# A change to a kernel

A Trainium2 kernel in raw Bass. Each change is traced through the code before it is run; then its result is given, and at the end why.

## The inputs

From the reference program:

~~~python
D_MODEL = 1024
BATCH = 1
SEQ = 256
DEPTH = 1
CTX_LEN = 256
GRID_W = 64
D_MIX = D_MODEL
HEAD_DIM = 64
D_POOL = D_MIX // 4
D_RWKV = (D_MIX - D_POOL) // 2
D_HGRN = D_MIX - D_POOL - D_RWKV
POOL_WINDOWS = (2, 4, 8, 16)
N_POOL_GROUPS = len(POOL_WINDOWS)
POOL_GROUP = D_POOL // N_POOL_GROUPS
H_RWKV = D_RWKV // HEAD_DIM
H_HGRN = D_HGRN // HEAD_DIM
LORA_W = 64
LORA_A = 64
N_DIR = 2
HGRN_CHUNK = 32
D_RWKV_IN = 3 * D_RWKV + N_DIR * (LORA_W + LORA_A)
D_IN = D_POOL + D_RWKV_IN + 2 * D_HGRN + N_DIR * D_HGRN + D_MIX
ALPHA = float((2 * DEPTH) ** 0.25)
BETA = float((8 * DEPTH) ** -0.25)
LN_EPS = 1e-5
GN_EPS = 64e-5
RMS_EPS = 1e-6
DEPTH_2 = 2
SB_HEADS = 8
FOX_HEADS = 8
DSA_HEADS = 8
DSA_KV_HEADS = 2
DSA_GROUP = DSA_HEADS // DSA_KV_HEADS
IDX_HEADS = 4
IDX_DIM = 64
BRANCH_WIDTH = SB_HEADS * HEAD_DIM
N_BRANCH = 3
D_FF = 4 * D_MODEL
ROPE_THETA = 500000.0
ROT_DIM = HEAD_DIM // 4
Q_BLOCK = 128
TOPK_MAX = 256
NORM_EPS = 1e-6
COL_TOTAL = sum(COL_SIZES)
def setup_inputs(seed=0):
    out = dict(first_inputs(seed))
    for name, value in second_inputs(seed + 1).items():
        if name != "x":
            out[name + "_2"] = value
    return out
def setup_inputs(seed=0):
    import zlib
    import numpy as np
    out = dict(_drawn_inputs(seed))
    spreads = {}
    factors = {'rwkv_a0': 4.52,
     'rwkv_gn_g': 3.821,
     'rwkv_gn_b': 5.895,
     'hgrn_norm_g': 3.7,
     'g_final_2': 7.443,
     'pool_scale': 3.165}
    for name, (base, spread) in spreads.items():
        noise = np.random.default_rng([zlib.crc32(name.encode()), seed]).standard_normal(out[name].shape)
        drawn = base * np.exp(spread * noise) if base else spread * noise
        out[name] = jnp.asarray(drawn.astype(out[name].dtype))
    for name, factor in factors.items():
        out[name] = (out[name] * factor).astype(out[name].dtype)
    return out
~~~

## The kernel

This version passes the check below. Parts that the changes do not touch are left out, as marked.

~~~python
import collections
import math
from contextlib import ExitStack
import numpy as np
import concourse.bass as bass
from concourse import mybir
F32 = mybir.dt.float32
I32 = mybir.dt.int32
ALU = mybir.AluOpType
ACT = mybir.ActivationFunctionType
AX = mybir.AxisListType.X
P = 128
D = 1024
KT = D // P
T = 256
HALF = 64
MODC = 3 * D
N_RW = 384
JT = N_RW // P
# ... lines 20 to 26 left out
DECAY = float(np.exp(-0.5))
# ... lines 28 to 107 left out
class Banks:
    def __init__(self, sem, name, plan, loops=0, first=0, banks=NB):
        self.plan, self.loops, self.first, self.banks = plan, loops, first, banks
        self.filled = sem(name + "_filled")
        self.emptied = {"A": sem(name + "_emptied_act"), "D": sem(name + "_emptied_dve")}
# ... lines 113 to 116 left out
    def bank(self, g):
        return self.first + self.at[g] % self.banks
    def _full(self, g):
        return sum(1 for x, _ in self.plan[:self.at[g] + 1] if x)
# ... lines 121 to 125 left out
            sem, n = (self.filled, self.n_filled) if which == "P" else (self.emptied[which], self.n_emptied[which])
            eng.sem_inc(sem, n)
    def wait_filled(self, eng, g, it=0, before=0):
        n = self._full(g) + (0 if before or not self.loops else self.n_filled)
        eng.wait_ge(self.filled, it * self.n_filled + n)
# ... lines 131 to 135 left out
        k, before = self.at[g] - self.banks, 0
# ... lines 137 to 148 left out
class Pool:
    def __init__(self, sem, name, plan, first, banks):
        self.filled = sem(name + "_filled")
        self.emptied = {"A": sem(name + "_emptied_act"), "D": sem(name + "_emptied_dve")}
        self.first, self.at, self.fill, self.empty, self.before = first, {}, {}, {}, {}
# ... lines 154 to 162 left out
    def bank(self, g):
        return self.first + self.at[g]
    def wait_filled(self, eng, g):
        eng.wait_ge(self.filled, self.fill[g])
# ... lines 167 to 179 left out
def order_of_streams():
    turns, steps = list(TAIL), []
    for j in range(JT):
        more = j + 1 < JT
        turns += list("SSS" + "ILHIHILHIHILHIHL")
        if more:
            n = "N" if j else ""
            turns += list(f"IEQ{n}IEQ{n}IEQ{n}IEIEQ{n}EQ{n}IEQ{n}" + "CECHCHECHCHECHCHC" + "Y")
        else:
            turns += list("IQNIQNIQNIQNQNIQNIM" + "CMCMCMCMCMCMCMCM" + "YMNNMNMNNMMMMN")
    met = collections.Counter()
    for x in turns:
        n = len(GROUPS[x])
        steps.append((x, met[x] // n, met[x] % n))
        met[x] += 1
    for x in GROUPS:
        assert met[x] == (1 if x in "TM" else JT) * len(GROUPS[x]), (x, met[x])
    return steps
def run_streams(**streams):
    for x, _, _ in order_of_streams():
        next(streams[x])
    for x in streams.values():
        assert next(x, None) is None
PRODUCTS_FIRST = (1, 6, 7, 5, 2, 3, 4)
PRODUCTS_IN_STEPS = (PRODUCTS_FIRST[0:2], PRODUCTS_FIRST[2:4], PRODUCTS_FIRST[4:6], PRODUCTS_FIRST[6:7])
# ... lines 205 to 211 stand in the diff
          [(f"{x}{d}", e, 2) for d in range(2) for x, e in (("up", "D"), ("low", "A"))], [(f"t0{d}", "A", 1) for d in range(2)]],
    "L": [[(f"lk{d}", "D", 2)] for d in range(2)] + [[(f"akb{d}", "D", 2)] for d in range(2)],
    "I": [x for l in range(1, 7) for x in ([(f"i{l}{d}", "A", 1) for d in range(2)],
                                           [(f"{y}{l}{d}", "D", 1) for d in range(2) for y in ("xt" if l < 6 else "x")])],
    "C": [x for c in range(4) for x in ([(f"rhs{c}{d}", "A", 1) for d in range(2)],
                                        [(f"{y}{c}{d}", "A" if y == "u" else "D", 1) for y in ("us" if c < 3 else "u") for d in range(2)])],
    "Y": [[("y", "D", 1)]],
    "Q": [[], [], [("osq", "A", 1)], [], [], []],
    "N": [[("yc", "D", 1)], [], [("yvar", "A", 1)], [], [], []],
    "M": [[]] * 16,
    "H": [[("itok", "A", 2)], [("diag", "D", 2)], [("lev0", "D", 2)], [("ktok", "A", 1), ("lev1", "D", 2)], [("lev2", "D", 2)],
          [("state", "D", 1), ("lev3", "D", 2)], [("lev4", "D", 2)], [("lev5", "D", 2)], [("lev6", "D", 2)], [("cross", "A", 2)], [], [("o", "D", 1)]],
}
def pool_of(x, j, k):
    if x in "YN" and j == JT - 1:
        return "rwkv"
    if x == "S":
# ... lines 229 to 235 stand in the diff
              + [("colsA", "D"), ("colsB", "D"), ("modT", "D")] + [(f"u{t}", "D") for t in range(4)]
              + [(f"u_{m}", "D") for m in PRODUCTS_FIRST] + [(f"u{t}", "D") for t in range(8, 11)])
PLAN_TOKENS = [(f"xt{k}", "AD"[k % 2], 1) for k in range(KT)]
PLAN_READ = [("lnsum", "D"), ("lnvar", "A")]
# ... lines 240 to 248 left out
def plan_layer():
    p = [("ss1", "A", 1), ("qc0", "A", 1), ("qc1", "A", 1), ("kc", "A", 1), ("qi", "A", 1), ("vc", "A", 1), ("ki", "A", 1), ("wi", "D", 1),
         ("fl", "A", 1)]
    p += [("rqc0", "D", 1), ("rqc1", "D", 1), ("rkc", "D", 1), ("rqi", "D", 1), ("rki", "D", 1)]
    for x in HEAD_PARTS:
        if x == "va":
            p += [(f"dot{n}", "A", 2) for n in range(2)]
        p += [(f"{x}_{m}", "A" if m == 1 else "D", 1) for m in HEAD_PRODUCTS]
    for i in range(len(PAIRS) + 1):
        if i < len(PAIRS):
            p += [(f"z{i}", "A" if PAIRS[i][0] == "A" else "D", 2)]
            p += [(f"gl{i // 2}_{m}", "A" if m == 1 else "D", 1) for m in GATE_STEPS[i % 2][0]]
        if i:
            p += [(f"wT{i - 1}", "A", 2)]
# ... lines 263 to 272 left out
    def wait_filled(self, eng, g, l):
        Pool.wait_filled(self, eng, (g, l))
# ... lines 275 to 278 left out
    def bank(self, g, l):
        return Pool.bank(self, (g, l))
# ... lines 281 to 285 left out
def build(nc, a, out, first=True, second=True, dump=None):
    ctx = ExitStack()
    with ctx:
        sems = {}
        def sem(name):
            if name not in sems:
                sems[name] = ctx.enter_context(nc.semaphore(name))
            return sems[name]
        arena = ctx.enter_context(nc.sbuf_tensor("arena", [P, 207 * 256], F32))
# ... lines 295 to 315 left out
        def eps(x):
            return epsc[:, EPS.index(x):EPS.index(x) + 1]
        def cst(name):
            o, n, of_layers = CONST[name]
            return (const2 if of_layers else const)[:, o:o + n]
# ... lines 321 to 324 left out
        us = take(11 * 512, (11, 512))
# ... lines 326 to 330 left out
        rc = take(JT * 5, (JT, 5))
# ... lines 332 to 342 left out
        dmid, nmid, ecol = take(8, (2, 4)), take(8, (2, 4)), take(16, (2, 2, 4))
# ... lines 344 to 347 left out
        hz = take(6 * 512, (6, 512))
        safe = top[0]
        pl = take(2 * T, (2, T))
        kn, rn = take(512), take(512)
        bt = take(2 * T, (2, T))
        px = take(2 * 512, (2, 512))
# ... lines 354 to 378 left out
        sw, la, cl, km = [slots[1][:, n * 1024:(n + 1) * 1024].rearrange("p (d t) -> p d t", d=2) for n in range(4)]
        nd, n6, xh, xth = [slots[0][:, n * 1024:(n + 1) * 1024].rearrange("p (d u t) -> p d u t", d=2, t=HALF) for n in range(4)]
        xf, lkm = [slots[2][:, n * 2048:(n + 1) * 2048].rearrange("p (d u t) -> p d u t", d=2, t=P) for n in range(2)]
# ... lines 382 to 471 left out
        tl = Pool(sem, "tail", plan_of("tail"), 0, 4)
        rw = Pool(sem, "rwkv", plan_of("rwkv"), 0, 4)
        ep = Pool(sem, "prepare", plan_of("prepare"), 4, 2)
# ... lines 475 to 485 left out
        def bank(b, g, l=None):
            return psum[:, b.bank(g) if l is None else b.bank(g, l), :]
# ... lines 488 to 495 left out
        HALVES = [slice(0, HALF), slice(HALF, P)]
# ... lines 497 to 509 left out
            return w[:, 0:half, 0:T], w[:, 0:half, T:512], w[:, half:KT, 0:T], w[:, half:KT, T:512]
        def token_halves(x, n=P):
            return x[:, 0:half, 0:n], x[:, 0:half, n:2 * n], x[:, half:KT, 0:n], x[:, half:KT, n:2 * n]
        def head_quarters(x, dst):
# ... lines 514 to 519 stand in the diff
        block = ctx.enter_context(nc.Block())
        @block.sync
        def _(sp):
            sp.dma_start(const[:, 0:FIRST_CONST], a["const"][:, 0:FIRST_CONST]).then_inc(s_const, 16)
            for n, (w, c0, c1, s) in enumerate(FIRST):
                if USERS_BEFORE[n]:
                    sp.wait_ge(s_used, USERS_BEFORE[n])
                if n == 2:
                    for i, name in enumerate(("ctx", "x")):
                        sp.dma_start(x4[:, 2 * i:2 * i + 2, :], a[name][0].rearrange("(m p) d -> p m d", p=P)).then_inc(sem("x_landed"), 16)
                if n == 6:
                    sp.dma_start(const[:, FIRST_CONST:], a["const"][:, FIRST_CONST:]).then_inc(s_tables, 16)
                if n == 15:
                    ep.wait_filled(sp, f"btok1_{JT - 1}")
# ... lines 534 to 539 stand in the diff
                    sp.dma_start(ring[:, s, 0:k0, 0:c1 - c0], rows_of(a[w][0], 0, k0, c0, c1)).then_inc(sem("first_half_landed"), 16)
                sp.dma_start(ring[:, s, k0:KT, 0:c1 - c0], rows_of(a[w][0], k0, KT, c0, c1)).then_inc(s_slot[s], 16)
            def chunk(l, i, pieces):
                n = len(FIRST) + i
                if l == 0 and i < SLOTS:
                    sp.wait_ge(s_used, USERS_BEFORE[n])
                    if i == 0:
                        rw.wait_emptied(sp, f"u31_{JT - 1}")
                        rw.wait_filled(sp, f"y_{JT - 1}")
                else:
                    before, end = divmod(l * LAYER_CHUNKS + i - SLOTS, LAYER_CHUNKS)
                    if CHUNK_ENDS[end]:
                        ly.wait_filled(sp, CHUNK_ENDS[end], before)
                    else:
                        sp.wait_ge(sem("down_read"), 6 * before + (end - 28 - (end > 31)) + 1)
                for dst, src in pieces:
                    sp.dma_start(dst, src).then_inc(s_slot[n % SLOTS], 16)
# ... lines 557 to 560 left out
            if second:
                for l in range(LAYERS):
                    for i, pieces in enumerate(LAYER_IN):
# ... lines 564 to 580 left out
                ly.wait_filled(sp, "up1", LAYERS - 1)
                sp.dma_start(gfb, a["g_final_2"].unsqueeze(0).to_broadcast([P, D])).then_inc(sem("final_gain_landed"), 16)
            if dump:
                sp.wait_ge(sem("finished"), 1)
                views = dict(vars_of())
                for name in dump:
                    sp.dma_start(a[name], views[name]).then_inc(s_out, 16)
                sp.wait_ge(s_out, 16 * len(dump))
            else:
                for m in range(2):
                    for n in range(2):
                        en.wait_emptied(sp, f"fin{m}{n}")
                        sp.dma_start(out[0, m * P:(m + 1) * P, n * 512:(n + 1) * 512], fin[:, m, n * 512:(n + 1) * 512]).then_inc(s_out, 16)
                sp.wait_ge(s_out, 64)
        @block.gpsimd
        def _(gp):
# ... lines 597 to 608 left out
            gp.drain()
# ... lines 610 to 613 left out
            if first:
# ... lines 615 to 618 left out
                gp.drain()
                gp.tensor_tensor(t2, x22, t1, ALU.subtract)
                gp.tensor_tensor(t3, x22, x12, ALU.subtract)
                gp.drain()
                gp.tensor_tensor(t4, t2, x21, ALU.subtract)
                gp.drain().then_inc(sem("first_tokens_summed"), 1)
                for i, n in enumerate(FIRST_BY_SEVEN):
# ... lines 626 to 629 left out
                    gp.drain()
                    gp.tensor_tensor(s2, s1, w11, ALU.subtract)
                    gp.tensor_tensor(w21, w11, w21, ALU.subtract)
                    gp.drain().then_inc(sem("first_weights_summed"), 1)
                    gp.tensor_tensor(s4, w12, s2, ALU.subtract)
                    gp.drain().then_inc(sem("first_weights_summed"), 1)
                gp.wait_ge(s_used, 15)
                for x in (lkm, akb, xf, acc):
                    gp.memset(x, 0.0)
                gp.drain().then_inc(sem("zeroed"), 1)
# ... lines 640 to 645 stand in the diff
                        ly.wait_emptied(gp, "br23", l - 1)
                    for i in range(len(HEAD_PARTS)):
                        n = len(FIRST) + 3 + i
# ... lines 649 to 654 left out
                        gp.drain()
                        gp.tensor_tensor(s2, s1, w11, ALU.subtract)
                        gp.tensor_tensor(w21, w11, w21, ALU.subtract)
                        gp.drain().then_inc(sem("head_weights_summed"), 1)
                        gp.tensor_tensor(s4, w12, s2, ALU.subtract)
                        gp.drain().then_inc(sem("head_weights_summed"), 1)
                    for c in range(GATES):
# ... lines 662 to 671 left out
                        gp.drain()
# ... lines 673 to 675 left out
                        gp.drain().then_inc(sem("gate_weights_summed"), 1)
# ... lines 677 to 682 left out
                        gp.drain().then_inc(sem("gate_weights_summed"), 1)
        def norm_sum(pe, take_bank, b, g, ready, l):
            v = take_bank(b, g, l)
            for k in range(KT):
                pe.wait_ge(sem(ready), l * KT + k + 1)
                mm = pe.matmul(v[:, 0:T], cst("ones"), sq[:, k, :], start=k == 0, stop=k == KT - 1)
# ... lines 689 to 698 left out
        def prepare_tensor(pe, j, take_bank, turn):
            for x, w, src in (("w", wup, us[:, 9, :]), ("a", aup, us[:, 10, :])):
                if x == "w" and j == 0:
                    pe.wait_ge(sem("tanh_ready"), 1)
                bs = [take_bank(ep, f"{x}{d}_{j}") for d in range(2)]
                for d, r in enumerate(HALVES):
# ... lines 705 to 712 stand in the diff
            pe.wait_ge(sem("e_bonus"), j + 1)
            b = take_bank(ep, f"bonus_{j}")
            for d in range(2):
                mm = pe.matmul(b[:, 0:T], cst("blocks"), bt[:, d, :], start=d == 0, stop=d == 1)
            mm.then_inc(ep.filled, 1)
            yield
            yield
        def score_tensor(pe, j, take_bank, turn):
            b = take_bank(ep, f"vtok_{j}")
            for c in range(4):
                mm = turn(b[:, c * P:(c + 1) * P], us[:, j + 6, c * P:(c + 1) * P])
            mm.then_inc(ep.filled, 1)
            for d in range(2):
                pe.wait_ge(sem("e_keys"), 2 * j + d + 1)
                for g, src in (("ktok", km), ("btok", la)):
                    b = take_bank(ep, f"{g}{d}_{j}")
                    for c in range(4):
                        mm = turn(b[:, c * P:(c + 1) * P], src[:, d, c * P:(c + 1) * P])
                    mm.then_inc(ep.filled, 1)
            yield
            if j == 0:
                tl.wait_all(pe)
            for d in range(2):
# ... lines 736 to 738 left out
                for c in range(4):
                    for h, m in ((0, 0), (1, 1), (0, 1), (1, 0)):
                        r, q = HALVES[h], slice(c * P + m * HALF, c * P + (m + 1) * HALF)
                        mm = pe.matmul(b[HALVES[m], h, c * HALF:(c + 1) * HALF], la[r, d, q], px[r, d, q], start=True, stop=True)
# ... lines 743 to 790 left out
        def inverse_tensor(pe, j, take_bank, turn):
            for l in range(1, 7):
# ... lines 793 to 803 left out
                for d in range(2):
# ... lines 805 to 811 left out
                    else:
                        corner_units(pe, b, xth[:, d], HALVES[d], wh[:, d], HALVES[d])
                yield
        def chain_tensor(pe, j, take_bank, turn):
            ident = cst("ident")
            for c in range(4):
                for d in range(2):
                    n = seq_chunk(c, d)
                    if c == 0 and d == 0:
                        ep.wait_emptied(pe, f"vtok_{j}")
                        rw.wait_emptied(pe, f"lk1_{j}")
                    b = take_bank(rw, f"rhs{c}{d}_{j}")
                    for h, r in enumerate(HALVES):
                        mm = pe.matmul(b[:, r], lkm[:, d, 4 * h + n, :], vt[:, n, r], start=h == 0, stop=c == 0 and h == 1,
                                       skip_group_check=True)
                    if c:
                        rw.wait_emptied(pe, f"s{c - 1}{d}_{j}")
                        mm = pe.matmul(b[:, 0:P], px[:, d, n * P:(n + 1) * P], rs[:, d, (c - 1) % 2, :], start=False, stop=True,
                                       skip_group_check=True)
                    mm.then_inc(rw.filled, 1)
                yield
                for d in range(2):
# ... lines 834 to 839 stand in the diff
                        mm = pe.matmul(u[:, r], xf[:, d, 4 * h + n, :], rh[:, d, r], start=True, stop=True)
                    mm.then_inc(rw.filled, 1)
                if c < 3:
                    for d in range(2):
                        n = seq_chunk(c, d)
                        if c == 0:
                            ep.wait_emptied(pe, f"btok{d}_{j}")
# ... lines 847 to 853 left out
        def read_tensor(pe, j, take_bank, turn):
# ... lines 855 to 857 left out
            for d in range(2):
                rw.wait_emptied(pe, f"u3{d}_{j}")
                for c in (2, 3):
# ... lines 861 to 865 left out
                    for m, right in ((q, vt[:, n, :]), (2 + q, ru[:, d, c % 2, :])):
                        for h, r in enumerate(HALVES):
# ... lines 868 to 871 left out
        def rwkv_out_tensor(pe, j, take_bank, turn):
            of, pool = y_pool(j), norm_pool(j)
            of.wait_emptied(pe, f"y_{j}")
            pe.matmul(take_bank(pool, f"yc_{j}")[:, 0:T], cst("centre"), yacc[:, j, :], start=True, stop=True).then_inc(pool.filled, 1)
# ... lines 876 to 879 left out
            pe.matmul(b[:, 0:T], cst("blocks"), yacc[:, j, :], start=True, stop=True).then_inc(pool.filled, 1)
# ... lines 881 to 884 left out
        def hgrn_out_tensor(pe, j, take_bank, turn):
# ... lines 886 to 889 left out
            pe.matmul(b[:, 0:T], cst("blocks"), us[:, j, 0:T], start=True, stop=True).then_inc(hg.filled, 1)
# ... lines 891 to 894 left out
        def mixed_out_tensor(pe):
            for n in range(4):
                if n % 2 == 0:
                    w = use_chunk(pe, 15 + n // 2)
                if n == 0:
                    for b in (ep, hg):
                        b.wait_all(pe)
                    pe.wait_ge(sem("o_mixed"), JT)
                    pe.wait_ge(sem("y_mixed"), JT - 1)
# ... lines 904 to 1001 left out
        def layer_tensor(pe, l, take_bank, turn):
# ... lines 1003 to 1051 left out
            for g, of, src in (("rqc0", "qc0", qc[:, 0:2]), ("rqc1", "qc1", qc[:, 2:4]), ("rkc", "kc", kc), ("rqi", "qi", qi)):
                ly.wait_emptied(pe, of, l)
                b = take_bank(ly, g, l)
                pe.matmul(b, cst("rot"), src.rearrange("p a t -> p (a t)"), start=True, stop=True).then_inc(ly.filled, 1)
            ly.wait_emptied(pe, "ki", l)
            b = take_bank(ly, "rki", l)
            pe.matmul(b[:, 0:T], cst("rot"), ki, start=True, stop=True).then_inc(ly.filled, 1)
# ... lines 1059 to 1079 left out
            for i in range(last + 1):
                if i < last:
# ... lines 1082 to 1086 left out
                    kk = kc[:, p // 2] if kind == "C" else {"A": ka, "B": kb}[kind][:, p]
# ... lines 1088 to 1189 left out
        def _(pe):
            ident, ones, blocks = cst("ident"), cst("ones"), cst("blocks")
            def used():
                pe.drain().then_inc(s_used, 1)
            def take_bank(b, g, it=None):
                if it is None:
                    b.wait_free(pe, g)
                else:
                    b.wait_free(pe, g, it)
                return bank(b, g, it)
# ... lines 1200 to 1218 left out
            if first:
# ... lines 1220 to 1285 left out
                def tail_tensor():
                    def gate(n, w):
                        b = take_bank(tl, f"g{n}_0")
# ... lines 1289 to 1292 left out
                        mm.then_inc(tl.filled, 1)
                    w = use_chunk(pe, 7)
                    for t in range(4):
                        project(take_bank(tl, f"fh{t}_0"), t, 7, w, t * P).then_inc(tl.filled, 1)
# ... lines 1297 to 1299 left out
                    for c in (1, 2):
                        for ms in PRODUCTS_IN_STEPS:
                            for m in ms:
                                product(take_bank(tl, f"f{c}_{m}_0"), c, m).then_inc(tl.filled, 1)
# ... lines 1304 to 1306 left out
                    def gain(i):
                        w = use_chunk(pe, 11 + i)
                        b = take_bank(tl, f"gt{i}_0")
                        for k in range(KT):
# ... lines 1311 to 1316 stand in the diff
                        for k in range(KT):
                            mm = pe.matmul(b[:, 0:T], xt[:, k, T + m * P:T + (m + 1) * P], w[:, k, 0:T], start=k == 0, stop=k == KT - 1)
                        mm.then_inc(tl.filled, 1)
# ... lines 1320 to 1324 left out
                    tl.wait_emptied(pe, "pv1_0")
                    for n in range(2):
                        b = take_bank(tl, f"pool{n}_0")
                        for gg in range(2):
                            g = 2 * n + gg
                            for m in range(2):
                                mm = pe.matmul(b[gg * HALF:(gg + 1) * HALF, m * P:(m + 1) * P], pv[:, m, g * HALF:(g + 1) * HALF],
                                               cst(f"pool{g}"), start=True, stop=True)
                        mm.then_inc(tl.filled, 1)
# ... lines 1334 to 1342 left out
                    for n in range(2):
                        b = take_bank(tl, f"pmix{n}_0")
                        tl.wait_emptied(pe, f"pool{n}_0")
# ... lines 1346 to 1348 left out
                        mm.then_inc(tl.filled, 1)
                    b = take_bank(tl, "gtT_0")
                    tl.wait_emptied(pe, "gt1_0")
                    for t in range(KT):
                        mm = turn(b[:, 2 * t:2 * t + 2], grow[0:2, t * P:(t + 1) * P])
                    mm.then_inc(tl.filled, 1)
# ... lines 1355 to 1361 left out
                run_streams(T=tail_tensor(), E=turns_of(prepare_tensor, pe, take_bank, turn), S=turns_of(score_tensor, pe, take_bank, turn),
                            L=turns_of(full_tensor, pe, take_bank, turn), I=turns_of(inverse_tensor, pe, take_bank, turn),
                            C=turns_of(chain_tensor, pe, take_bank, turn), Y=turns_of(read_tensor, pe, take_bank, turn),
                            H=turns_of(hgrn_tensor, pe, take_bank, turn), Q=turns_of(hgrn_out_tensor, pe, take_bank, turn),
                            N=turns_of(rwkv_out_tensor, pe, take_bank, turn), M=mixed_out_tensor(pe))
                pe.wait_ge(sem("y_mixed"), JT)
# ... lines 1368 to 1407 left out
        def norm_scalar(act, b, g, squares, l, done, emptied, wait):
            act.activation(rsq[:, 0:1], one_, ACT.Sqrt)
            for k in range(KT):
                wait(k)
                act.activation(sq[:, k, :], xr[:, k, :], ACT.Square).then_inc(sem(squares), 1)
            b.wait_filled(act, g, l)
            emptied(b, act.activation(rsq, bank(b, g, l)[:, 0:T], ACT.Sqrt, bias=eps(NORM_EPS), scale=1.0 / D))
        def layer_scalar(act, l, copy, done, emptied):
# ... lines 1416 to 1431 left out
            act.drain()
            act.activation(fe[f8], fs[f8], ACT.Abs)
            act.drain()
            act.activation(fe[f8], fe[f8], ACT.Exp, scale=-1.0)
            act.drain()
# ... lines 1437 to 1501 left out
            for c in range(FIRST_SEVEN, 8):
                first_product(f"up{c}")
                for n in (2 * c, 2 * c + 1):
# ... lines 1505 to 1507 left out
                    act.drain()
                    act.activation(v, v, ACT.Square).then_inc(sem("hidden_squared"), 1)
            first_product("dn0")
            act.wait_ge(sem("mlp_added"), 4 * l + 2)
            first_product("dn1")
        def prepare_scalar(act, j, copy, done, emptied):
# ... lines 1514 to 1521 stand in the diff
                    emptied(ep, act.activation(dst[:, d, :], bank(ep, f"{x}{d}_{j}"), ACT.Sigmoid, bias=col(name, 3 * d + j)))
            gates("w", sw, "rwkv_w0")
            yield
            gates("a", la, "rwkv_a0")
            done("e_gates")
# ... lines 1527 to 1530 left out
            for d in range(2):
                if j == 0:
                    act.wait_ge(sem("fh_added"), d + 1)
                for s in (slice(0, T), slice(T, 2 * T)):
                    act.activation(turned(hf[:, d, s], d), hz[:, 3 * d + j, s], ACT.Sigmoid)
                    act.activation(turned(hk[:, d, s], d), hz[:, 3 * d + j, s], ACT.Sigmoid, scale=-1.0)
                if d:
# ... lines 1538 to 1564 stand in the diff
            def tokens(g, dst):
                ep.wait_filled(act, f"{g}_{j}")
                emptied(ep, copy(dst.rearrange("p c t -> p (c t)"), bank(ep, f"{g}_{j}")))
            tokens("vtok", vt)
# ... lines 1569 to 1572 left out
            for d in range(2):
                g = f"low{d}_{j}"
                rw.wait_filled(act, g)
                r = HALVES[1 - d]
# ... lines 1577 to 1583 left out
        def full_scalar(act, j, copy, done, emptied):
            for _ in GROUPS["L"]:
# ... lines 1586 to 1588 left out
        def rwkv_out_scalar(act, j, copy, done, emptied):
# ... lines 1590 to 1592 left out
            act.activation(yacc[:, j, :], bank(pool, f"yc_{j}")[:, 0:T], ACT.Square)
# ... lines 1594 to 1600 left out
            act.drain()
            yield
            act.activation(yacc[:, j, :], yacc[:, j, :], ACT.Exp, scale=-0.5)
# ... lines 1604 to 1606 left out
        def hgrn_out_scalar(act, j, copy, done, emptied):
            hg.wait_emptied(act, f"o_{j}")
            act.activation(us[:, j, 0:T], oacc[:, j, :], ACT.Square)
# ... lines 1610 to 1614 left out
            emptied(hg, act.activation(us[:, j, 0:T], bank(hg, f"osq_{j}")[:, 0:T], ACT.Ln, bias=eps(RMS_EPS), scale=1.0 / HALF))
            act.drain()
            yield
            act.activation(us[:, j, 0:T], us[:, j, 0:T], ACT.Exp, scale=-0.5)
# ... lines 1619 to 1624 left out
        def inverse_scalar(act, j, copy, done, emptied):
            for l in range(1, 7):
                for d in range(2):
                    g = f"i{l}{d}_{j}"
                    r = slice(0, P) if l < 6 else HALVES[d]
# ... lines 1630 to 1635 stand in the diff
                for d in range(2):
                    rw.wait_filled(act, f"rhs{c}{d}_{j}")
                    emptied(rw, copy(rh[:, d, :], bank(rw, f"rhs{c}{d}_{j}")[:, 0:P]))
                yield
# ... lines 1640 to 1643 left out
        def hgrn_scalar(act, j, copy, done, emptied):
# ... lines 1645 to 1656 left out
            for r in HALVES:
# ... lines 1658 to 1666 left out
        def _(act):
            def copy(dst, src, scale=1.0):
                return act.activation(dst, src, ACT.Copy, scale=scale)
            def done(name):
                act.drain().then_inc(sem(name), 1)
            def emptied(b, ins):
                ins.then_inc(b.emptied["A"], 1)
# ... lines 1674 to 1681 left out
            if first:
# ... lines 1683 to 1693 left out
                for k in range(0, KT, 2):
                    xp.wait_filled(act, f"xt{k}")
                    b = bank(xp, f"xt{k}")
                    for s in range(2):
                        ins = act.activation(xt[:, k, s * T:(s + 1) * T], b[:, s * T:(s + 1) * T], ACT.Identity,
                                             bias=modc[:, k, 1 - s:2 - s], scale=modc[:, KT + k, 1 - s:2 - s])
# ... lines 1700 to 1703 left out
                def tail_scalar():
                    def gate(n):
                        tl.wait_filled(act, f"g{n}_0")
                        emptied(tl, act.activation(mix[:, 2 * n:2 * n + 2, :], bank(tl, f"g{n}_0").rearrange("p (a t) -> p a t", a=2), ACT.Silu))
                    for t in range(4):
                        tl.wait_filled(act, f"fh{t}_0")
# ... lines 1710 to 1715 left out
                        act.drain()
# ... lines 1717 to 1723 left out
                    def gain(i):
                        tl.wait_filled(act, f"gt{i}_0")
# ... lines 1726 to 1729 left out
                    for n in range(2):
                        tl.wait_filled(act, f"pool{n}_0")
# ... lines 1732 to 1752 left out
                for k in range(KT):
                    act.wait_ge(sem("centred"), k + 1)
                    act.activation(sq[:, k, :], xr[:, k, :], ACT.Square).then_inc(sem("ln_squared"), 1)
                rd.wait_filled(act, "lnvar")
                emptied(rd, act.activation(rstd_ln, bank(rd, "lnvar")[:, 0:T], ACT.Ln, bias=eps(LN_EPS), scale=1.0 / D))
                act.drain()
# ... lines 1759 to 1806 left out
        def first_vector(dve, done, emptied, bc, fence):
# ... lines 1808 to 1868 left out
            def tail_vector():
# ... lines 1870 to 1892 left out
                for m in range(2):
                    tl.wait_filled(dve, f"pv{m}_0")
# ... lines 1895 to 1897 left out
                for n in range(2):
                    tl.wait_filled(dve, f"pmix{n}_0")
# ... lines 1900 to 1902 left out
                tl.wait_filled(dve, "gtT_0")
# ... lines 1904 to 1928 left out
            dve.sem_inc(rd.emptied["D"], 1)
            dve.wait_ge(sem("ln_scaled"), 1)
            gain = cols[:, COL["g_mix_2"]:COL["g_mix_2"] + KT]
            for k in range(KT):
                dve.scalar_tensor_tensor(xr[:, k, :], xr[:, k, :], col("ln_g", k), rstd_ln, ALU.mult, ALU.mult)
                fence()
# ... lines 1935 to 1950 stand in the diff
                dve.tensor_tensor(km[:, d, :], km[:, d, :], k, ALU.mult)
                fence()
                dve.tensor_tensor(w, c, w, ALU.subtract)
                last = c[:, (0 if d else P - 1)::P]
                e, m = ecol[:, j % 2, d], dmid[:, d]
                dve.scalar_tensor_tensor(e, last, -DECAY, m, ALU.mult, ALU.add)
                fence()
                if d == 0:
                    dve.tensor_tensor(e[:, 0:3], e[:, 0:3], m[:, 1:4], ALU.subtract)
                else:
# ... lines 1961 to 1986 stand in the diff
                dve.tensor_tensor(px[:, d, :], kn, sw[:, d, :], ALU.mult)
                dve.tensor_tensor(rl[:, d, :], us[:, j, T:2 * T], pl[:, d, :], ALU.mult)
                done("s_queries")
            yield
            for d in range(2):
                dve.tensor_copy(xh[:, d], bc(cst("half_ident"), 8))
            fence()
            for d in range(2):
# ... lines 1995 to 1997 left out
                dst = halves_of(xh[:, d].rearrange("p u t -> p (u t)"), 0, not d).rearrange("p (h n) b -> p h n b", h=2)
                src = two(rw, g, 0, T).rearrange("p h (n x) -> p h n x", x=2)[:, :, :, 0 if d else 1]
                emptied(rw, dve.copy_predicated(dst.rearrange("p h n b -> p h (n b)").rearrange("p h (u n) -> p h u n", u=4),
# ... lines 2001 to 2005 left out
        def full_vector(dve, j, done, emptied, bc, fence):
            if j == 0:
                dve.wait_ge(sem("zeroed"), 1)
            for g, dst, masks in (("lk", lkm, ("before", "after")), ("akb", akb.rearrange("p d h m t -> p d (h m) t"), ("upto", "from"))):
                for d in range(2):
                    rw.wait_filled(dve, f"{g}{d}_{j}")
                    emptied(rw, dve.copy_predicated(dst[:, d], bc(cst_int(masks[d]), 8),
                                                    blocks_of(two(rw, f"{g}{d}_{j}").rearrange("p h n -> p (h n)"))))
                    yield
        def inverse_vector(dve, j, done, emptied, bc, fence):
            def put(dst, g, l, up):
                n = 1 << l
                part = lambda v: v.rearrange("p u (n h b) -> p u n h b", h=2, b=n)[:, :, :, int(up), :]
                mask = bc(cst_int(f"half_up{l}" if up else f"half_down{l}"), 8)
                emptied(rw, dve.copy_predicated(part(dst), part(mask), part(blocks_of(bank(rw, g), HALF))))
# ... lines 2021 to 2029 stand in the diff
                        rw.wait_filled(dve, f"t{l}{d}_{j}")
                        put(xth[:, d], f"t{l}{d}_{j}", l, d == 1)
                    else:
# ... lines 2033 to 2038 stand in the diff
                yield
                if c < 3:
                    for d in range(2):
                        n = seq_chunk(c, d)
                        rw.wait_filled(dve, f"s{c}{d}_{j}")
                        emptied(rw, dve.scalar_tensor_tensor(rs[:, d, c % 2, :], bank(rw, f"s{c}{d}_{j}")[:, 0:P],
                                                             ecol[:, j % 2, d, n:n + 1], cst("blocks"), ALU.mult, ALU.mult))
# ... lines 2046 to 2070 left out
        def hgrn_out_vector(dve, j, done, emptied, bc, fence):
            m = mix[:, 5 + j, :]
            if j == 0:
                tl.wait_all(dve)
# ... lines 2075 to 2132 left out
                    emptied(hg, dve.tensor_tensor(hstate, blocks_of(bank(hg, f"state_{j}")[:, 0:T]), bc(cst("blocks"), 2), ALU.mult))
# ... lines 2134 to 2158 left out
        def layer_vector(dve, l, done, emptied, bc, fence):
# ... lines 2160 to 2247 left out
            def masked(i):
# ... lines 2249 to 2252 left out
                bias = cst("causal") if kind == "B" else bias_c
# ... lines 2254 to 2449 left out
        def _(dve):
            def done(name):
                dve.drain().then_inc(sem(name), 1)
            def emptied(b, ins):
                ins.then_inc(b.emptied["D"], 1)
# ... lines 2455 to 2459 left out
            fence = dve.drain
# ... lines 2461 to 2530 left out
~~~

## The check

Each version is built for the chip and then run in the instruction-level simulator with its race detector on. The run must end, and the outputs must be finite and agree with the reference within bounds. A version can fail by a data race, a semaphore race, a deadlock, NaN or inf, wrong values, a read of memory that it has not written, or a refusal by the build. The simulator fills memory that was never written with NaN and refuses most reads of bytes that still belong to an earlier tile.

## Change 1, to the kernel above

~~~diff
--- before.py
+++ after.py
@@ -205,7 +205,7 @@
 GROUPS = {
     "T": [[(f"fh{t}", "A", 1)] for t in range(4)]
          + [[(f"f{c}_{m}", "D", 1) for m in ms] for c in (1, 2) for ms in PRODUCTS_IN_STEPS]
-         + [[("pv0", "D", 1), ("pv1", "D", 1)], [("gt0", "A", 1)], [("pool0", "A", 1), ("pool1", "A", 1)], [("gt1", "A", 1)],
+         + [[("kk1", "A", 1), ("kk2", "A", 1), ("pv0", "D", 1), ("pv1", "D", 1)], [("gt0", "A", 1)], [("pool0", "A", 1), ("pool1", "A", 1)], [("gt1", "A", 1)],
             [("g0", "A", 1)], [("g1", "A", 1)], [("pmix0", "D", 1), ("pmix1", "D", 1), ("gtT", "D", 1)], [("g2", "A", 1)], [("g3", "A", 1)]],
     "E": [[("w0", "A", 1), ("w1", "A", 1)], [("a0", "A", 1), ("a1", "A", 1), ("kk", "A", 1)], [], [], [], [], [], [], [("bonus", "D", 1)], []],
     "S": [[("vtok", "A", 1)] + [(f"{x}{d}", "A", 1) for d in range(2) for x in ("ktok", "btok")],
@@ -229,7 +229,8 @@
         return "rwkv" if k else "prepare"
     return {"T": "tail", "E": "prepare", "Y": "prepare", "N": "hgrn", "Q": "hgrn", "H": "hgrn", "M": "out"}.get(x, "rwkv")
 def plan_of(pool):
-    return [(f"{g}_{j}", e, n) for x, j, k in order_of_streams() for g, e, n in GROUPS[x][k] if pool_of(x, j, k) == pool]
+    return [(f"{g}_{j}", e, n) for x, j, k in order_of_streams() for g, e, n in GROUPS[x][k]
+            if pool_of(x, j, k) == pool and not (g == "kk" and j)]
 def padded(plan, banks=NB):
     return plan + [(None, None)] * (-len(plan) % banks)
 PLAN_SETUP = ([("colsC", "D"), ("mod0", "A"), ("mod1", "A")] + [(f"xr{g}", "D") for g in range(4)] + [("mod2", "A"), ("mod3", "A")]
@@ -514,6 +515,8 @@
             if x[0] == "v":
                 return dst[:, 0, 0:T], dst[:, 1, 0:T], dst[:, 0, T:512], dst[:, 1, T:512]
             return dst[:, 0:2, 0:P], dst[:, 0:2, P:T], dst[:, 2:4, 0:P], dst[:, 2:4, P:T]
+        def norm_of(j):
+            return (rn, hz[:, 0, :], hz[:, 3, :])[j]
         def vars_of():
             return dict(xr=xr, ht=ht)
         N_SMALL = len(STACK_A) + len(STACK_B) + 6
@@ -534,6 +537,7 @@
                     rw.wait_filled(sp, f"akb1_{JT - 1}")
                 if n == 16:
                     rw.wait_emptied(sp, f"x61_{JT - 1}")
+                    sp.wait_ge(sem("corners_placed"), JT)
                 k0 = 0
                 if n == 0:
                     k0 = KT // 2
@@ -640,6 +644,7 @@
             if second:
                 if first:
                     gp.wait_ge(sem("h_gates"), JT)
+                    gp.wait_ge(sem("e_keys"), 2 * JT)
                 gp.dma_start(const2, a["const2"]).then_inc(sem("const2_landed"), 16)
                 for l in range(LAYERS):
                     if l:
@@ -705,8 +710,9 @@
                     pe.matmul(bs[d], w[r, j * P:(j + 1) * P], src[r, :], start=True, stop=True).then_inc(ep.filled, 1)
                 if x == "w":
                     yield
-            pe.wait_ge(sem("e_squared"), j + 1)
-            pe.matmul(take_bank(ep, f"kk_{j}"), cst("blocks"), rn, start=True, stop=True).then_inc(ep.filled, 1)
+            if j == 0:
+                pe.wait_ge(sem("e_squared"), 1)
+                pe.matmul(take_bank(ep, "kk_0"), cst("blocks"), rn, start=True, stop=True).then_inc(ep.filled, 1)
             yield
             for _ in range(6):
                 yield
@@ -834,6 +840,7 @@
                     n = seq_chunk(c, d)
                     if c == 0:
                         rw.wait_emptied(pe, f"x6{d}_{j}")
+                        pe.wait_ge(sem("corners_placed"), j + 1)
                     u = take_bank(rw, f"u{c}{d}_{j}")
                     rw.wait_emptied(pe, f"rhs{c}{d}_{j}")
                     for h, r in enumerate(HALVES):
@@ -1311,6 +1318,8 @@
                             mm = pe.matmul(b[0:2, :], silu_c[:, k, :], w[:, k, :], start=k == 0, stop=k == KT - 1)
                         mm.then_inc(tl.filled, 1)
                         used()
+                    for i in (1, 2):
+                        pe.matmul(take_bank(tl, f"kk{i}_0"), cst("blocks"), px[:, i - 1, :], start=True, stop=True).then_inc(tl.filled, 1)
                     w = use_chunk(pe, 10)
                     for m in range(2):
                         b = take_bank(tl, f"pv{m}_0")
@@ -1514,8 +1523,10 @@
             if j:
                 rw.wait_filled(act, f"akb1_{j - 1}")
                 ep.wait_filled(act, f"btok1_{j - 1}")
-            act.activation(rn, us[:, 3 + j, :], ACT.Square, scale=rc[:, j, 0:1])
-            done("e_squared")
+            if j == 0:
+                for i, dst in enumerate((rn, px[:, 0, :], px[:, 1, :])):
+                    act.activation(dst, us[:, 3 + i, :], ACT.Square, scale=rc[:, i, 0:1])
+                done("e_squared")
             def gates(x, dst, name):
                 for d in range(2):
                     ep.wait_filled(act, f"{x}{d}_{j}")
@@ -1538,27 +1549,38 @@
                     copy(iback.rearrange("p (s t) -> p s t", t=T), hi[:, j, :].rearrange("p (s t) -> p s t", t=T)[:, :, ::-1])
                     done("h_gates")
                 yield
-            ep.wait_filled(act, f"kk_{j}")
-            emptied(ep, act.activation(rn, bank(ep, f"kk_{j}"), ACT.Ln, bias=eps(1e-12)))
-            act.drain()
-            yield
-            act.activation(rn, rn, ACT.Exp, scale=-0.5)
-            done("e_norm")
-            yield
-            for d in range(2):
+            def growing(d):
                 act.wait_ge(sem("e_cumulated"), 2 * j + d + 1)
                 for c in range(4):
                     q = slice(c * P, (c + 1) * P)
                     act.activation(sw[:, d, q], sw[:, d, q], ACT.Exp, scale=-DECAY, bias=dmid[:, d, c:c + 1])
-                    if c >= 2:
-                        act.activation(pl[:, d, (c - 2) * P:(c - 1) * P], cl[:, d, q], ACT.Exp, scale=-DECAY, bias=dmid[:, d, c:c + 1])
+            def falling(d):
+                for c in (2, 3):
+                    act.activation(pl[:, d, (c - 2) * P:(c - 1) * P], cl[:, d, c * P:(c + 1) * P], ACT.Exp, scale=-DECAY, bias=dmid[:, d, c:c + 1])
                 act.activation(ecol[:, j % 2, d], ecol[:, j % 2, d], ACT.Exp)
                 act.drain()
                 for c in range(4):
                     q = slice(c * P, (c + 1) * P)
                     act.activation(cl[:, d, q], cl[:, d, q], ACT.Exp, scale=DECAY, bias=nmid[:, d, c:c + 1])
                 done("e_decays")
-                yield
+            if j == 0:
+                ep.wait_filled(act, "kk_0")
+                emptied(ep, act.activation(rn, bank(ep, "kk_0"), ACT.Ln, bias=eps(1e-12)))
+                for i in (1, 2):
+                    tl.wait_filled(act, f"kk{i}_0")
+                    emptied(tl, act.activation(norm_of(i), bank(tl, f"kk{i}_0"), ACT.Ln, bias=eps(1e-12)))
+                act.drain()
+                for i in range(JT):
+                    act.activation(norm_of(i), norm_of(i), ACT.Exp, scale=-0.5)
+                done("e_norm")
+            growing(0)
+            falling(0)
+            yield
+            yield
+            yield
+            growing(1)
+            yield
+            falling(1)
             yield
             yield
         def score_scalar(act, j, copy, done, emptied):
@@ -1630,6 +1652,12 @@
                     rw.wait_filled(act, g)
                     emptied(rw, copy(wh[r, d].rearrange("p u t -> p (u t)"), bank(rw, g)[r]))
                 yield
+                if l == 6:
+                    act.wait_ge(sem("corners_ready"), j + 1)
+                    for d in range(2):
+                        for r in HALVES:
+                            copy(xf[r, d, :, r], xh[r, d])
+                    done("corners_placed")
                 yield
         def chain_scalar(act, j, copy, done, emptied):
             for c in range(4):
@@ -1935,16 +1963,14 @@
                 dve.tensor_scalar(raw[:, k, :], xr[:, k, :], col("ln_b", k), gain[:, k:k + 1], ALU.add, ALU.mult).then_inc(sem("raw1_ready"), 1)
                 dve.tensor_scalar(xr[:, k, :], xr[:, k, :], col("ln_b", k), None, ALU.add).then_inc(sem("residual_ready"), 1)
         def prepare_vector(dve, j, done, emptied, bc, fence):
-            yield
-            yield
             k = us[:, 3 + j, :]
-            for d in range(2):
-                if d == 0:
-                    dve.wait_ge(sem("e_gates"), j + 1)
+            def cumulated(d):
                 w, c = sw[:, d, :], cl[:, d, :]
                 dve.tensor_tensor_scan(turned(c, d), cst("keep"), turned(w, d), 0.0, ALU.mult, ALU.add)
                 dve.tensor_scalar(km[:, d, :], la[:, d, :], rc[:, j, 1:2], rc[:, j, 2:3], ALU.mult, ALU.add)
                 fence()
+            def levelled(d):
+                w, c = sw[:, d, :], cl[:, d, :]
                 at = HALF - 1 + d
                 dve.tensor_scalar(dmid[:, d], c[:, at::P], DECAY, None, ALU.mult)
                 dve.tensor_scalar(nmid[:, d], c[:, at::P], -DECAY, None, ALU.mult)
@@ -1961,26 +1987,38 @@
                     dve.tensor_tensor(e[:, 1::2], e[:, 1::2], m[:, 0::2], ALU.subtract)
                     dve.tensor_tensor(e[:, 0:1], e[:, 0:1], m[:, 3:4], ALU.subtract)
                 done("e_cumulated")
-                yield
-            yield
-            dve.wait_ge(sem("e_norm"), j + 1)
-            dve.scalar_tensor_tensor(kn, k, rc[:, j, 0:1], rn, ALU.mult, ALU.mult)
-            for d in range(2):
-                dve.scalar_tensor_tensor(bt[:, d, :], us[:, j, T:2 * T], rc[:, j, 3 + d:4 + d], km[:, d, T:2 * T], ALU.mult, ALU.mult)
-            fence()
-            done("e_bonus")
-            yield
-            for d in range(2):
+            def keyed(d):
                 dve.tensor_tensor(la[:, d, :], kn, la[:, d, :], ALU.mult)
                 dve.wait_ge(sem("e_decays"), 2 * j + d + 1)
                 dve.tensor_tensor(km[:, d, :], km[:, d, :], cl[:, d, :], ALU.mult)
                 fence()
                 dve.scalar_tensor_tensor(la[:, d, :], la[:, d, :], -1.0, cl[:, d, :], ALU.mult, ALU.mult)
                 done("e_keys")
-                yield
+            yield
+            yield
+            dve.wait_ge(sem("e_gates"), j + 1)
+            cumulated(0)
+            levelled(0)
+            yield
+            cumulated(1)
+            yield
+            yield
+            yield
+            levelled(1)
+            for d in range(2):
+                dve.scalar_tensor_tensor(bt[:, d, :], us[:, j, T:2 * T], rc[:, j, 3 + d:4 + d], km[:, d, T:2 * T], ALU.mult, ALU.mult)
+            done("e_bonus")
+            yield
+            if j == 0:
+                dve.wait_ge(sem("e_norm"), 1)
+            dve.scalar_tensor_tensor(kn, k, rc[:, j, 0:1], norm_of(j), ALU.mult, ALU.mult)
+            fence()
+            yield
+            keyed(0)
             yield
             ep.wait_filled(dve, f"bonus_{j}")
             emptied(ep, dve.tensor_tensor(bon[:, j, :], bank(ep, f"bonus_{j}")[:, 0:T], us[:, 6 + j, T:2 * T], ALU.mult))
+            keyed(1)
             yield
         def score_vector(dve, j, done, emptied, bc, fence):
             for d in range(2):
@@ -2021,9 +2059,6 @@
             for l in range(1, 7):
                 yield
                 for d in range(2):
-                    if l == 6:
-                        for r in HALVES:
-                            dve.tensor_copy(xf[r, d, :, r], xh[r, d])
                     rw.wait_filled(dve, f"x{l}{d}_{j}")
                     if l < 6:
                         put(xh[:, d], f"x{l}{d}_{j}", l, d == 0)
@@ -2033,6 +2068,8 @@
                         r, q = HALVES[d], HALVES[1 - d]
                         emptied(rw, dve.tensor_copy(xf[r, d, :, q], blocks_of(bank(rw, f"x6{d}_{j}")[r], HALF)))
                 fence()
+                if l == 5:
+                    done("corners_ready")
                 yield
         def chain_vector(dve, j, done, emptied, bc, fence):
             for c in range(4):
~~~

### Trace

1. Hunks in order.
   - `GROUPS["T"]`: the `pv` step gains `kk1`, `kk2` (tail pool, banks 0-3, emptied by "A").
   - `plan_of`: drops `kk_1`, `kk_2` from "prepare" (banks 4-5).
   - `norm_of`: rn, hz[0], hz[3].
   - sync: the n == 16 load also waits `corners_placed` >= 3.
   - gpsimd: `const2` also waits `e_keys` >= 6.
   - prepare_tensor: only `kk_0` remains.
   - chain_tensor: u0 waits `corners_placed` >= j+1.
   - tail_tensor: two matmuls read px.
   - prepare_scalar: three Squares at j = 0, and `growing`/`falling` split out.
   - inverse_scalar: copies xh into xf.
   - prepare_vector: resequenced.
   - inverse_vector: loses its xf copies and signals `corners_ready`.

2. Do the generator step counts still match? `GROUPS["E"]` has 10 entries.
   - The new vector code yields twice, then after cumulated(0)/levelled(0), cumulated(1), two empty turns, levelled(1) with bt, kn, keyed(0), and keyed(1): 2+1+1+2+1+1+1+1 = 10.
   - The replaced scalar part had 1+1+2+2 = 6 yields. The new one has yield x3, one after growing(1), one after falling(1), one more: 6.
   - In prepare_tensor the yields stay outside the new `if`. In inverse_scalar and inverse_vector they are untouched. Counts agree.

3. Can the new E waits form a cycle? Number the turns 0-9. The old scalar total must be 10, so the replaced part begins at turn 4.
   - ACT turn 4 waits `e_cumulated` 2j+1, given by DVE turn 2. ACT turn 7 (`growing(1)`) waits 2j+2, given by DVE turn 6.
   - DVE turn 7 waits `e_norm` once, from ACT turn 4. DVE turn 8 waits `e_decays` 2j+1 from ACT turn 4. DVE turn 9 waits 2j+2 from ACT turn 8, and `bonus` from PE turn 8, itself behind `e_bonus` of DVE turn 6.
   - Each producer stands in an earlier or equal turn with no reverse edge, for j = 0, 1 and 2.

4. The j = 0 exception: ACT turn 4 waits `tl.wait_filled(act, f"kk{i}_0")`, which PE issues at T step 12.
   - PE takes kk1, kk2 before `pv`, matching the plan order. Before them come fh (A) and the f products (D).
   - `TAIL` is left out. Two things depend on it: whether E turn 1, holding PE's only printed `e_squared` wait, precedes T step 12, and whether ACT empties kk1/kk2 before gt0, as the plan lists.
   - No printed line shows either ordering broken. E turns 5-7 on PE only yield, so PE can run past ACT's wait towards T step 12. This place stays open, without a demonstrated fault.

5. Who writes px before the matmul, and who overwrites it? ACT's `act.activation(dst, us[:, 3 + i, :], ACT.Square, ...)` fills rn, px[0] and px[1], then `done("e_squared")` drains.
   - The next writer is DVE's `dve.tensor_tensor(px[:, d, :], kn, sw[:, d, :], ALU.mult)` in stream S. By then DVE has waited `e_norm` >= 1, which ACT signals after kk2 was filled, so PE's reads are complete.
   - Each moving operand and each output is [128, 512] fp32, one 2 KiB bank, the limit the Trainium skill gives for a matmul output.
   - us[4] and us[5] are read earlier than before. The wait on their writers is in left-out lines, and rows 9 and 10 already feed the gates of the same turns. px's address aliases are likewise unseen.

6. Is hz[0] or hz[3] still needed when ACT writes norms there?
   - Only j = 0 reads `hz[:, 3 * d + j, s]` as rows 0 and 3. These Sigmoids come earlier in the same generator, after `fh_added` >= 1 and 2, so DVE's additions precede.
   - For j = 1 the rows are 1 and 4, for j = 2 they are 2 and 5.
   - ACT executes Ln, `act.drain()`, Exp in place, then done's drain before `e_norm`. The Trainium skill calls ACT's queue strict FIFO but does not call that a visibility fence; the drains supply it between the dependent Ln and Exp.
   - DVE reads norm_of(1) and norm_of(2) with no second wait, but all three were written before the first `e_norm`.
   - If `const2` reuses hz, the added `gp.wait_ge(sem("e_keys"), 2 * JT)` follows DVE's last kn computation, which closes that reuse.

7. Does rn keep its value? Formerly each j rewrote it. Now only j = 0 writes it, and DVE reads it at j = 0 turn 7. No printed later line writes it.

8. DVE arithmetic after reordering.
   - cumulated(d) ends with `fence()`. levelled(d) rebinds w and c, then scales km by k, with a fence before `w = c - w`. For d = 1 the other streams' turns intervene, but sw[1], cl[1] and dmid[1] are touched only later, by ACT after `e_cumulated` 2j+2.
   - bt reads km after levelled(1), whose done drains, and before keyed multiplies km by cl. `done("e_bonus")` drains before signalling.
   - kn is fenced. keyed writes la, then km, fences, and rereads la. Values equal the former ones.

9. The ACT split. `growing` writes sw; `falling` reads cl into pl, drains, then overwrites cl and signals. growing(0) directly precedes falling(0), and growing(1) precedes falling(1), so each `e_decays` still covers sw, pl, ecol and cl.
   - For the next j, DVE overwrites cl and dmid after having waited `e_decays` 2j+2 in keyed(1). pl and sw are rewritten behind the existing `akb1_{j - 1}` wait.

10. Corners. The removed DVE copies become ACT `copy(xf[r, d, :, r], xh[r, d])`.
    - RAW: DVE's l = 5 puts, `fence()`, `done("corners_ready")`; ACT waits j+1. The same chain carries `zeroed`, which full_vector awaited at j = 0.
    - DVE's l = 6 writes go to `xf[r, d, :, q]`, disjoint quadrants.
    - PE reads of xf in u0 wait both `x6` emptied and `corners_placed`; u1-u3 follow on PE.

11. Removing the copy from DVE loses its program order ahead of the next `dve.tensor_copy(xh[:, d], ...)`. Is ACT's read of xh ordered before that?
    - DVE's chain waits `s0{d}_{j}` filled. PE issues s0 after u0, which waited `corners_placed` j+1. The order string puts all C of j before the next SSS, so for j = 0 and 1 the chain holds.
    - At the last j the reuser is a load: n == 16 now waits `corners_placed` >= 3, all three increments.
    - ACT's rewrite of xf at j+1 follows its own `u3` evacuations, which waited for PE.

12. Pool arithmetic. Dropping kk_1 and kk_2 from both plan and takes keeps "prepare" consistent: a1, then bonus. `tl.wait_all` counts the longer tail plan, and both additions are emptied on "A" as declared.

13. Weighing: no printed line yields a fault. The riskiest new access is ACT's read of xh, closed by `pe.wait_ge(sem("corners_placed"), j + 1)` before u0. The remaining exposure is the unseen `TAIL` order: a race on px, or emptied counts out of plan order. The forecast is a pass.

Verdict before the run: it passes the check (chance of passing: 75 in 100).

### Result

The version passed the check. It also gave the right result on a Trainium2 chip.

## Why change 1 passed

A near version failed with a data race:

~~~text
RaceCondition: Single-core race (core 0)
WRITE(arena) without proper synchronization with prior op READ(arena) which is Activation instruction #286, but this WRITE is only synchronized with Activation instructions through #285. The current op is SDMA packets on HWDGE queue of SP (qSPDynamicHW) engines 0,1,2,3,4,5,6,7,8,9,10,11,12,13,14,15 (#21 on engine 0).
Prior Instruction I-9911 : ACT Activation wait:S[corners_ready]>=3 out=[dt.float32@arena_set+8192:[[52992, 64], [128, 8], [1, 64]]] in=[dt.float32@arena_set+2048:[[52992, 64], [1, 512]], 0, 1, 0] func=ActivationFunctionType.Copy 
[cut]
~~~

From that version to this one:

~~~diff
--- before.py
+++ after.py
@@ -538,4 +538,5 @@
                 if n == 16:
                     rw.wait_emptied(sp, f"x61_{JT - 1}")
+                    sp.wait_ge(sem("corners_placed"), JT)
                 k0 = 0
                 if n == 0:
~~~

The riskiest spot is the last reuse of `xh`. The change moves its diagonal-block copy into `xf` from DVE to ACT: `copy(xf[r, d, :, r], xh[r, d])`. On DVE the copies preceded the x61 evacuation in the queue, so `rw.wait_emptied(sp, f"x61_{JT - 1}")` covered them. Once they are on ACT it no longer does: x61's emptying implies ACT's level-6 `wh` copies, which PE's x6 needs, but not the corner copies that follow them.

For j = 0 and 1 the next `xh` write is DVE's, after C, where u0 waited `corners_placed`. For j = 2 the rewriter is a load, held by `sp.wait_ge(sem("corners_placed"), JT)`, the line the near version lacks.

Its message fits. The prior read is an ACT Copy waiting `corners_ready` >= 3, so j = 2, with input at element 2048 (`xh`, third 1024-block of `slots[0]`, d = 0) and output at 8192 (`xf`). The writer is an SP load, synchronised with ACT only through #285, one before the copy #286. That the load is n == 16's is likely; the slot is not printed.

The rule, from the message: a write must be synchronised with another engine's prior read of its bytes. `done("corners_placed")` drains ACT before incrementing, so a value of 3 means the last copies are finished.

The trace in hindsight. Step 11 decided it: it asked who orders ACT's read of `xh` before its reuse, and found the load's wait of 3 for the last j.

False: step 13, "closed by `pe.wait_ge(sem("corners_placed"), j + 1)`". That line closes j = 0 and 1; the near version has it and still raced. The last read is closed by `sp.wait_ge(sem("corners_placed"), JT)`.

Steps 4 and 5 rested on left-out lines: `TAIL`, the writers of `us` and the aliases of `px`. Step 3 inferred turn 4 from the ten groups, since lines between are left out. The pass settles step 4's doubt about the order of kk1, kk2 and the `e_squared` wait, and step 13's doubts about `px` and the emptied counts, for this program.

To carry over. When a read moves to another engine, list every later writer of its bytes, loads included, and check that each waits, directly or through a chain of waits, on the new engine's completion, or, if it is on the new engine itself, follows such a wait or an explicit drain, because the old engine's queue order alone no longer makes waits on its later work cover it.
